# A change to a kernel

A Trainium2 kernel in raw Bass. Each change is traced through the code before it is run; then its result is given, and at the end why.

## The inputs

From the reference program:

~~~python
D_MODEL = 1024
BATCH = 1
SEQ = 512
DEPTH = 1
CHUNK = 64
SB_BLOCK = 128
SB_HEADS = 8
SB_HEAD_DIM = 64
SB_WIDTH = SB_HEADS * SB_HEAD_DIM
RET_HEADS = 8
RET_QK_DIM = 64
RET_V_DIM = 128
RET_QK_WIDTH = RET_HEADS * RET_QK_DIM
RET_V_WIDTH = RET_HEADS * RET_V_DIM
IN_COLS = 3 * SB_WIDTH + 2 * RET_QK_WIDTH + 2 * RET_V_WIDTH
N_BRANCHES = 2
ROPE_BASE = 10000.0
N_GROUPS = 4
EXPERTS_PER_GROUP = 4
N_EXPERTS = N_GROUPS * EXPERTS_PER_GROUP
TOP_K_IN_GROUP = 2
D_FF_EXPERT = 512
EPS = 1e-6
HEAD_DIM = 64
MIX_WIDTH = D_MODEL
N_HEADS_A = (MIX_WIDTH // 2) // HEAD_DIM
N_HEADS_B = (MIX_WIDTH // 2) // HEAD_DIM
D_NOPE = HEAD_DIM
D_ROPE = HEAD_DIM // 2
KV_RANK = 2 * HEAD_DIM
V_DIM = HEAD_DIM
IDX_HEADS = 8
IDX_DIM = HEAD_DIM
TOPK_MAX = 256
Q_BLOCK = 128
DILATED_PATTERNS = ((128, 1), (512, 4), (2048, 16))
CROSS_HEADS = 4
CROSS_HEAD_DIM = D_MODEL // CROSS_HEADS
MEM_TOKENS = 256
D_FF = 4 * D_MODEL
ROPE_THETA = 10000.0
NORM_EPS = 1e-6
_drawn_inputs = setup_inputs
def setup_inputs(seed=0):
    out = dict(first_inputs(seed))
    for name, value in second_inputs(seed + 1).items():
        if name != "x":
            out[name + "_2"] = value
    return out
def setup_inputs(seed=0):
    import zlib
    import numpy as np
    out = dict(_drawn_inputs(seed))
    spreads = {}
    factors = {'b_gate': 3.686,
     'ret_norm_g': 3.066,
     'b_group_router': 3.861,
     'b_expert_router': 4.508,
     'norm_mix_g_2': 3.004,
     'kv_norm_g_2': 8.0,
     'norm_cross_g_2': 8.0,
     'norm_mem_g_2': 8.0,
     'norm_mlp_g_2': 9.664,
     'norm_final_g_2': 7.425}
    for name, (base, spread) in spreads.items():
        noise = np.random.default_rng([zlib.crc32(name.encode()), seed]).standard_normal(out[name].shape)
        drawn = base * np.exp(spread * noise) if base else spread * noise
        out[name] = __import__('jax').numpy.asarray(drawn.astype(out[name].dtype))
    for name, factor in factors.items():
        out[name] = (out[name] * factor).astype(out[name].dtype)
    return out
~~~

## The kernel

This version passes the check below. Parts that the changes do not touch are left out, as marked.

~~~python
import numpy as np
import concourse.bass as bass
from concourse import mybir
F32 = mybir.dt.float32
FR = mybir.dt.float32r
I32 = mybir.dt.int32
U32 = mybir.dt.uint32
ACT = mybir.ActivationFunctionType
ALU = mybir.AluOpType
AX = mybir.AxisListType
P = 128
D = 1024
# ... lines 13 to 29 left out
RING = 2
# ... lines 31 to 44 left out
LAYERS = [("sb_q", 2), ("sb_k", 2), ("sb_v", 2), ("ret_v", 4), ("ret_q", 2), ("ret_k", 2),
          ("gate_sb", 4), ("sb_out", 2), ("ret_g", 4), ("gate_ret", 4), ("ret_out", 4), ("out", 4),
          ("k_mem", 4),
# ... lines 48 to 52 left out
FIRST_CHUNK, FIRST_TILE = {}, {}
_c = _t = 0
for _name, _n in LAYERS:
    FIRST_CHUNK[_name], FIRST_TILE[_name] = _c, _t
# ... lines 57 to 60 left out
def build(nc, d):
# ... lines 62 to 66 left out
    raw = [at(f"raw{b}", 8 * b, [P, CHUNK_COLS]) for b in range(RING)]
    w_hi = [at(f"w_hi{b}", 16 + 8 * b, [P, CHUNK_COLS], FR) for b in range(RING)]
    w_lo = [at(f"w_lo{b}", 32 + 8 * b, [P, CHUNK_COLS], FR) for b in range(RING)]
# ... lines 70 to 78 left out
    before = at("before", 130, [P, P])
# ... lines 80 to 88 left out
    raw_landed = [sem(f"raw_landed{b}") for b in range(RING)]
    hi_ready = sem("hi_ready")
    lo_ready = sem("lo_ready")
# ... lines 92 to 94 left out
    def load_chunk(sp, c, i=0):
        if isinstance(c, int) and c >= N_CHUNKS:
            return
        if c >= RING:
            sp.wait_ge(lo_ready, c - 1 + RING * i)
        sp.dma_start(raw[c % RING][:, :], d["w_dense"][c + RING * i]).then_inc(raw_landed[c % RING], 16)
    def split_hi(act, c, tiles_before, i=0, ti=0):
        if c >= N_CHUNKS:
            return
        if c >= RING:
            act.wait_ge(tile_done, tiles_before + ti)
        act.wait_ge(raw_landed[c % RING], 16 * (c // RING + 1) + 16 * i)
        act.activation(w_hi[c % RING][:, :], raw[c % RING][:, :], ACT.Copy).then_inc(hi_ready, 1)
    def split_lo(pool, c, i=0):
        if c >= N_CHUNKS:
            return
        pool.wait_ge(hi_ready, c + 1 + RING * i)
        pool.tensor_tensor(w_lo[c % RING][:, :], raw[c % RING][:, :], w_hi[c % RING][:, :].bitcast(F32),
                           ALU.subtract).then_inc(lo_ready, 1)
# ... lines 114 to 124 left out
    def dense_sync(sp, name, after=None):
        n, k = turns(name)
        c0 = FIRST_CHUNK[name]
# ... lines 128 to 133 left out
    def dense_pool(pool, name, after=None, halves_first=False, splits=2):
        n, k = turns(name)
        c0 = FIRST_CHUNK[name]
        def body(i):
            for b in range(k):
                if after and not halves_first:
                    after(pool, i, b)
                if b < splits:
                    split_lo(pool, c0 + 2 + b, i)
# ... lines 143 to 145 left out
    def dense_act(act, name, evac=None, hooks=None, ahead=True, tile_hooks=None, splits=2):
        n, k = turns(name)
        c0, t0, per = FIRST_CHUNK[name], FIRST_TILE[name], per_chunk(name)
# ... lines 149 to 186 left out
    def dense_pe(pe, name, ah, al, n_tok=S, kts=KT, hooks=None,
                 norm=None, tile_hooks=None, by_parts=False, step_hooks=None, together=False):
        n, k = turns(name)
        c0, t0, per = FIRST_CHUNK[name], FIRST_TILE[name], per_chunk(name)
        def body(i):
            for b in range(k):
                slot = (c0 + b) % RING
                wh = w_hi[slot][:, :].rearrange("p (m k n) -> p m k n", k=kts, n=P)
                wl = w_lo[slot][:, :].rearrange("p (m k n) -> p m k n", k=kts, n=P)
                if not by_parts or b or i:
                    pe.wait_ge(lo_ready, c0 + b + 1 + k * i)
# ... lines 198 to 201 left out
                for m, kt in steps:
# ... lines 203 to 208 left out
                    if norm and j == 0 and not (by_parts and i):
                        norm.wait_split(pe, kt + 1)
# ... lines 211 to 223 left out
    def dense_rows(pe, name, ah, al, hooks=None, norm=None):
        c0, t0 = FIRST_CHUNK[name], FIRST_TILE[name]
        for b in range(2):
            slot = (c0 + b) % RING
            wh, wl = (w[slot][:, :].rearrange("p (k n) -> p k n", n=S) for w in (w_hi, w_lo))
            pe.wait_ge(lo_ready, c0 + b + 1)
            for m in range(TB):
# ... lines 231 to 233 left out
                for k in range(4):
                    kt = 4 * b + k
                    if norm and m == 0:
                        norm.wait_split(pe, kt + 1)
# ... lines 238 to 246 left out
    class Norm:
# ... lines 248 to 275 left out
            self.vector_split(dve)
        def act_sum(self, act, arrived, meanwhile=None, root=True):
            if root:
                self.warm_up(act)
            for kt in range(KT):
                arrived(act, kt)
                self.square(act, kt)
            if meanwhile:
                meanwhile()
            if root:
                self.act_root(act)
        def warm_up(self, act):
            act.activation(warm[:, :], col("eps"), ACT.Sqrt)
        def square(self, act, kt):
            if kt >= len(self.sq):
                act.wait_ge(n_added, (KT - 1) * self.u + max(1, kt - len(self.sq)))
            act.activation(self.sq[kt % len(self.sq)][:, :], self.x[:, kt, :], ACT.Square).then_inc(n_squared, 1)
        def act_root(self, act):
            act.wait_ge(n_summed, self.u + 1)
            act.activation(self.rms[:, :], psum[:, self.bank, 0:self.n], ACT.Sqrt, scale=1.0 / D, bias=col("eps"))\
               .then_inc(n_rooted, 1)
        def act_split(self, act):
            if self.hi is not None:
                for kt in range(KT):
                    act.wait_ge(n_scaled, KT * self.a + kt + 1)
                    act.activation(self.hi[:, kt, :], self.y[kt % 3][:, :], ACT.Copy).then_inc(n_high, 1)
        def vector_sum(self, dve, arrived, invert=True):
            arrived(dve, KT - 1)
            for kt in range(1, KT):
                self.add_square(dve, kt)
            if invert:
                self.vector_invert(dve)
        def add_square(self, dve, kt):
            dve.wait_ge(n_squared, KT * self.u + kt + 1)
            if kt == 1:
                a, b = self.sq[:2]
            else:
                a, b = self.sum, self.sq[kt % len(self.sq)]
                dve.wait_ge(n_added, (KT - 1) * self.u + kt - 1)
            dve.tensor_tensor(self.sum[:, :], a[:, :], b[:, :], ALU.add).then_inc(n_added, 1)
        def vector_invert(self, dve):
            dve.wait_ge(n_rooted, self.u + 1)
            dve.reciprocal(self.rstd[:, :], self.rms[:, :]).then_inc(n_inverted, 1)
        def vector_split(self, dve, ready=None, between=None):
            if ready:
                ready()
            else:
                dve.wait_ge(n_inverted, self.u + 1)
            def low(kt):
                dve.wait_ge(n_high, self.s + kt + 1)
                dve.tensor_tensor(self.lo[:, kt, :], self.y[kt % 3][:, :], self.hi[:, kt, :].bitcast(F32),
                                  ALU.subtract).then_inc(n_low, 1)
            for kt in range(KT):
                if self.hi is not None and kt >= 3:
                    dve.wait_ge(n_low, self.s + kt - 2)
                y = self.y[kt % 3][:, :] if self.hi is not None else self.out[:, kt, :]
                dve.scalar_tensor_tensor(out=y, in0=self.x[:, kt, :], scalar=self.gain_of(kt), in1=self.rstd[:, :],
                                         op0=ALU.mult, op1=ALU.mult).then_inc(n_scaled, 1)
                if self.hi is not None and kt >= 1:
                    low(kt - 1)
                if between:
                    between(kt)
            if self.hi is not None:
                low(KT - 1)
        def high_gained(self, act, kt):
            act.activation(self.hi[:, kt, :], self.x[:, kt, :], ACT.Copy, scale=self.gain_of(kt)).then_inc(n_high, 1)
        def low_gained(self, dve, kt):
            dve.wait_ge(n_high, self.s + kt + 1)
            dve.scalar_tensor_tensor(out=self.lo[:, kt, :], in0=self.x[:, kt, :], scalar=self.gain_of(kt),
                                     in1=self.hi[:, kt, :].bitcast(F32), op0=ALU.mult, op1=ALU.subtract)\
               .then_inc(n_low, 1)
        def wait_inverted(self, eng):
            eng.wait_ge(n_inverted, self.u + 1)
        def pe(self, pe):
            pe.wait_ge(n_added, (KT - 1) * (self.u + 1))
            pe.matmul(psum[:, self.bank, 0:self.n], ones[:, :], self.sum[:, :], start=True, stop=True)\
              .then_inc(n_summed, 1)
    dve_step = sem("dve_step")
    steps = {"dve": 0}
    def link(dve, ins):
# ... lines 356 to 362 stand in the diff
            dve.wait_ge(tile_done, t0 + t + 1)
            dve.tensor_tensor(res[:, t, :], res[:, t, :], psum[:, (t0 + t) % 4, :], ALU.add).then_inc(bank_free, 1)
            if norm and t >= 1 and norm.hi is not None:
                norm.low_gained(dve, t - 1)
            if norm and t == KT - 1 and norm.hi is not None:
# ... lines 368 to 373 stand in the diff
                norm.vector_invert(dve)
    def residual_act(act, name, norm, root=True, gained=None, square_first=False):
        c0, t0 = FIRST_CHUNK[name], FIRST_TILE[name]
        norm.warm_up(act)
        for t in range(KT):
            if t % 2 == 1 and t < KT - 1:
                split_hi(act, c0 + 2 + t // 2, t0 + t + 1)
            act.wait_ge(bank_free, t0 + t + 5)
            if gained:
                gained(t)
            if t == KT - 1 and square_first:
                norm.square(act, t)
                split_hi(act, c0 + 2 + t // 2, t0 + t + 1)
                continue
            if t == KT - 1:
                split_hi(act, c0 + 2 + t // 2, t0 + t + 1)
            norm.square(act, t)
        if root:
            norm.act_root(act)
    sb_q = at("sb_q", 144, [P, 4, S])
    sb_k = at("sb_k", 152, [P, 4, S])
    sb_v = at("sb_v", 160, [P, TB, S])
    x_landed = [sem(f"x_landed{g}") for g in range(4)]
    norm1 = Norm("norm1", res, "mix", 152, hi=x_hi, lo=x_lo, bank=4, more_sq=(144, 146, 148, 150, 164, 166))
    u_hi = at("x_gained_hi", 168, [P, KT, S], FR)
    u_lo = at("x_gained_lo", 184, [P, KT, S], FR)
    u_high, u_low = sem("x_gained_high"), sem("x_gained_low")
    first_landed, first_high_done, first_low_done = sem("first_landed"), sem("first_high"), sem("first_low")
    first_w = d["w_dense"][0].rearrange("p (m k n) -> p m k n", k=KT, n=P)
    def by_k(t):
        return t[:, :].rearrange("p (m k n) -> p m k n", k=KT, n=P)
    CONSTS = [("ident", ident), ("neg_tri", neg_tri), ("before", before), ("cos64", cos64), ("sin64", sin64)]
    cols_landed = sem("cols_landed")
    tri_r, minus_r, ident_r = (at(n, 140 + i / 2, [P, P], FR) for i, n in enumerate(("neg_tri_r", "neg_ones_r", "ident_r")))
    hide_r = at("hide_r", 141.5, [P, 2, P], FR)
    rounded = sem("tables_rounded")
    N_CONSTS = 16 * len(CONSTS)
    fills = sem("fills")
    def norm_qkv_sync(sp):
        sp.dma_start(cols[:, :], d["cols"]).then_inc(cols_landed, 16)
        for g in range(4):
            if g == 0:
                sp.dma_start(by_k(raw[0])[:, :, 0:4, :], first_w[:, :, 0:4, :]).then_inc(first_landed, 16)
            if g == 2:
                sp.dma_start(by_k(raw[0])[:, :, 4:KT, :], first_w[:, :, 4:KT, :]).then_inc(raw_landed[0], 16)
            sp.dma_start(res[:, 2 * g:2 * g + 2, :], d["x"][:, 2 * g:2 * g + 2, :]).then_inc(x_landed[g], 16)
        load_chunk(sp, 1)
        load_chunk(sp, 2)
        for name, tile in CONSTS:
            sp.dma_start(tile[:, :], d[name]).then_inc(consts_landed, 16)
        load_chunk(sp, 3)
        for name in ("sb_q", "sb_k"):
            dense_sync(sp, name)
        sp.wait_ge(bank_free, FIRST_TILE["sb_k"] + 4 + 4)
        for g in range(2):
            other_rows(sp, g)
        dense_sync(sp, "sb_v")
    def norm_qkv_gpsimd(pool):
        pool.memset(ones[:, :], 1.0).then_inc(fills, 1)
        pool.memset(neg_ones[:, :], -1.0).then_inc(fills, 1)
        pool.wait_ge(lo_ready, 2)
        for name in ("sb_q", "sb_k", "sb_v"):
            dense_pool(pool, name)
    def norm_qkv_vector(dve):
        dve.wait_ge(cols_landed, 16)
        def first_low(part, high, low):
            dve.wait_ge(high, 1)
            k4 = slice(4 * part, 4 * part + 4)
            dve.tensor_tensor(by_k(w_lo[0])[:, :, k4, :], by_k(raw[0])[:, :, k4, :],
                              by_k(w_hi[0])[:, :, k4, :].bitcast(F32), ALU.subtract).then_inc(low, 1)
        def x_low(kt):
            dve.wait_ge(u_high, kt + 1)
            dve.scalar_tensor_tensor(out=u_lo[:, kt, :], in0=res[:, kt, :], scalar=col("mix", kt),
                                     in1=u_hi[:, kt, :].bitcast(F32), op0=ALU.mult, op1=ALU.subtract).then_inc(u_low, 1)
        def query(j):
            dve.wait_ge(tile_done, FIRST_TILE["sb_q"] + j + 1)
            dve.scalar_tensor_tensor(out=sb_q[:, j, :], in0=psum[:, (FIRST_TILE["sb_q"] + j) % 4, :],
                                     scalar=HD ** -0.5, in1=norm1.rstd[:, :], op0=ALU.mult, op1=ALU.mult)\
               .then_inc(bank_free, 1)
        def key(j):
# ... lines 454 to 459 left out
        first_low(1, hi_ready, lo_ready)
# ... lines 461 to 464 left out
        split_lo(dve, 1)
# ... lines 466 to 485 left out
    def norm_qkv_scalar(act):
# ... lines 487 to 502 left out
        act.wait_ge(raw_landed[0], 16)
# ... lines 504 to 521 left out
    def norm_qkv_tensor(pe):
# ... lines 523 to 525 left out
        class FirstParts:
            def wait_split(self, pe, n):
# ... lines 528 to 530 left out
                if n == 5:
                    pe.wait_ge(lo_ready, 1)
        dense_pe(pe, "sb_q", u_hi, u_lo, norm=FirstParts(), by_parts=True, tile_hooks={2: lambda: norm1.pe(pe)})
        dense_pe(pe, "sb_k", u_hi, u_lo)
        dense_rows(pe, "sb_v", x_hi, x_lo, norm=norm1)
# ... lines 536 to 547 left out
    V_C, V_T = FIRST_CHUNK["ret_v"], FIRST_TILE["ret_v"]
# ... lines 549 to 565 left out
    def sticks_tensor(pe):
        def ret_v_tile(j):
            b, m = j // 4, j % 4
            wh = w_hi[(V_C + b) % RING][:, :].rearrange("p (m k n) -> p m k n", k=KT, n=P)
            wl = w_lo[(V_C + b) % RING][:, :].rearrange("p (m k n) -> p m k n", k=KT, n=P)
            if m == 0:
                pe.wait_ge(lo_ready, V_C + b + 1)
# ... lines 573 to 802 left out
    def gate_sync(sp):
        for name in names3:
            to = {"ret_q": ret_q, "ret_k": ret_k}.get(name)
            if name == "ret_v":
                for b in range(4):
# ... lines 808 to 810 left out
                    load_chunk(sp, FIRST_CHUNK[name] + 4 + b)
# ... lines 812 to 834 left out
    def gate_tensor(pe):
# ... lines 836 to 838 left out
        dense_pe(pe, "sb_out", y_hi, y_lo, kts=4, norm=Parts(y_low))
# ... lines 840 to 903 left out
              .then_inc(rm_done, 1)
        scores(0)
        for h in range(HEADS):
            values(h)
            if h % 2 == 0 and h + 2 < HEADS:
                scores(h // 2 + 1)
            if h >= 1:
                mean_square(h - 1)
        mean_square(HEADS - 1)
    def retention_norm(dve, h):
        dve.wait_ge(rr_done, h + 1)
        dve.reciprocal(ret_rms[h][:, :], ret_rms[h][:, :]).then_inc(ri_done, 1)
        dve.wait_ge(ri_done, h + 1)
        dve.scalar_tensor_tensor(out=ret_y[:, h, :], in0=ret_y[:, h, :], scalar=col("ret", h),
                                 in1=ret_rms[h][:, :], op0=ALU.mult, op1=ALU.mult).then_inc(ry_done, 1)
    def retention_vector(dve):
        def decayed(h):
            dve.wait_ge(rs_done, h // 2 + 1)
            dve.wait_ge(r_landed[DECAY_AT[h]], 16 * DECAY_NTH[h])
            if h >= 3:
                dve.wait_ge(rv_done, h - 2)
            for j in range(TB):
                o, n = span(j)
                ins = dve.tensor_tensor(prod[h % 3][:, o:o + n], pair_scores(h, o, n), dec[DECAY_AT[h]][:, 0:n], ALU.mult)
                if h == 0 and j < TB - 1:
                    ins.then_inc(first_block, 1)
            ins.then_inc(rp_done, 1)
        for h in range(4):
            decayed(h)
        decayed(4)
        decayed(5)
        retention_norm(dve, 0)
        decayed(6)
        decayed(7)
        for h in range(1, HEADS - HEADS_NORMED_LATE):
            retention_norm(dve, h)
    def retention_scalar(act):
        norm_mem.warm_up(act)
        for h in range(HEADS + 1):
            if h < HEADS:
                act.wait_ge(rv_done, h + 1)
                act.activation(ret_y[:, h, :], psum[:, 5 + h % 3, :], ACT.Copy).then_inc(rc_done, 1)
                if h >= 2:
                    act.wait_ge(rm_done, h - 1)
                act.activation(ret_sq[h % 2][:, :], psum[:, 5 + h % 3, :], ACT.Square).then_inc(rsq_done, 1)
            if h >= 1:
                act.wait_ge(rm_done, h)
                act.activation(ret_rms[h - 1][:, :], psum[:, 5 + (h - 1) % 3, :], ACT.Sqrt, scale=1.0 / RV,
                               bias=col("eps")).then_inc(rr_done, 1)
    g_tmp = [at(f"g_tmp{b}", 144 + 2 * b, [P, S]) for b in range(4)]
    gate2 = at("gate2", 190, [P, KT, S])
    m_tmp = [at(f"m_tmp{b}", 152 + 2 * b, [P, S]) for b in range(4)]
    g_mul, g_hi, g_lo, m_add, m_hi, m_lo = (
        sem("mix_" + n) for n in ("gated", "gated_high", "gated_low", "sum", "high", "low"))
    mem = at("mem", 176, [P, KT, MEM])
    mem_landed = sem("mem_landed")
    m_high = at("mem_hi", 88, [P, KT, MEM], FR)
    m_low = at("mem_lo", 104, [P, KT, MEM], FR)
    m_rows = [nc.dram_tensor(f"mem_rows_{n}", [P, KT, MEM], F32).ap() for n in ("hi", "lo")]
    m_stored = sem("mem_rows_stored")
    norm_mem = Norm("norm_mem", mem, "mem", 184, n_tok=MEM, hi=m_high, lo=m_low, bank=7, rstd_kb=140, y_kb=141)
    norm2 = Norm("norm2", res, "ffn", 184, deferred=True)
    hn = at("hn", 144, [P, KT, S])
    hn_ready = sem("hn_ready")
    names5 = ("ret_g", "gate_ret", "ret_out", "out")
    def mix_sync(sp):
        sp.wait_ge(rv_done, HEADS)
        sp.dma_start(mem[:, :, :], d["mem"]).then_inc(mem_landed, 16)
        for name in names5[:-1]:
            dense_sync(sp, name)
        sp.wait_ge(m_lo, KT)
        for t, n in ((w_router[:, :, :], "w_router"), (b_router[:, :], "b_router"), (ranks[:, :], "ranks"),
                     (firsts[:, :], "firsts"), (dest[:, :], "dest"), (list_rows[:, :], "empty")):
            sp.dma_start(t, d[n]).then_inc(r_in, 16)
        for c in range(3):
            load_chunk(sp, FIRST_CHUNK["k_mem"] + c)
            if c == 0:
                norm_mem.wait_split(sp)
                sp.dma_start(m_rows[0], m_high[:, :, :].bitcast(F32)).then_inc(m_stored, 16)
                sp.dma_start(m_rows[1], m_low[:, :, :].bitcast(F32)).then_inc(m_stored, 16)
# ... lines 984 to 991 stand in the diff
            act.wait_ge(g_mul, t + 1)
            act.activation(y_hi[:, t, :], g_tmp[t % 4][:, :], ACT.Copy).then_inc(g_hi, 1)
        act.wait_ge(bank_free, t0 + 4)
        for t in range(KT):
            act.wait_ge(tile_done, t0 + t + 1)
            if t >= 4:
                act.wait_ge(g_lo, t - 3)
            act.activation(g_tmp[t % 4][:, :], psum[:, (t0 + t) % 4, :], ACT.Silu).then_inc(bank_free, 1)
            if t % 2 == 1:
                split_hi(act, c0 + 2 + t // 2, t0 + t + 1)
            if t >= 1:
                high(t - 1)
        high(KT - 1)
        norm_mem.act_sum(act, lambda e, kt: e.wait_ge(mem_landed, 16), root=False)
        dense_act(act, "gate_ret", lambda e, i, j, bank: e.activation(
            gate2[:, bass.ds(4 * i + j, 1), :], psum[:, bank:bank + 1, :], ACT.Sigmoid,
            bias=cols[:, bass.ds(4 * i + j + COLS["bgate"] + KT, 1)]).then_inc(bank_free, 1))
        norm_mem.act_root(act)
        t0, c0 = FIRST_TILE["ret_out"], FIRST_CHUNK["ret_out"]
        for t in range(KT):
            act.wait_ge(m_add, t + 1)
            act.activation(x_hi[:, t, :], mix[:, t, :], ACT.Copy).then_inc(m_hi, 1)
            if t % 2 == 1:
                split_hi(act, c0 + 2 + t // 2, t0 + t + 1)
        norm_mem.act_split(act)
        residual_act(act, "out", norm2, root=False, gained=lambda t: act.activation(
            hn[:, t, :], res[:, t, :], ACT.Copy, scale=col("ffn", t)).then_inc(hn_ready, 1), square_first=True)
    def mix_vector(dve):
        t0 = FIRST_TILE["ret_g"]
        def gated_low(t):
            dve.wait_ge(g_hi, t + 1)
            dve.tensor_tensor(y_lo[:, t, :], g_tmp[t % 4][:, :], y_hi[:, t, :].bitcast(F32), ALU.subtract)\
               .then_inc(g_lo, 1)
        for t in range(KT):
            dve.wait_ge(bank_free, t0 + t + 5)
            dve.wait_ge(ry_done, t + 1)
            dve.tensor_tensor(g_tmp[t % 4][:, :], g_tmp[t % 4][:, :], ret_y[:, t, :], ALU.mult).then_inc(g_mul, 1)
            if t >= 1:
                gated_low(t - 1)
            if t < HEADS_NORMED_LATE:
                retention_norm(dve, HEADS - HEADS_NORMED_LATE + t)
        gated_low(KT - 1)
        norm_mem.vector_sum(dve, lambda e, kt: None, invert=False)
        norm_mem.vector_invert(dve)
        t0 = FIRST_TILE["ret_out"]
        dve.wait_ge(bank_free, t0 + 4)
        def mix_low(t):
            dve.wait_ge(m_hi, t + 1)
            dve.tensor_tensor(x_lo[:, t, :], mix[:, t, :], x_hi[:, t, :].bitcast(F32), ALU.subtract).then_inc(m_lo, 1)
        for t in range(KT):
            dve.wait_ge(tile_done, t0 + t + 1)
            if t >= 4:
                dve.wait_ge(m_add, t - 3)
            dve.tensor_tensor(m_tmp[t % 4][:, :], psum[:, (t0 + t) % 4, :], gate2[:, t, :], ALU.mult)\
               .then_inc(bank_free, 1)
            dve.wait_ge(bank_free, t0 + t + 5)
            dve.tensor_tensor(mix[:, t, :], mix[:, t, :], m_tmp[t % 4][:, :], ALU.add).then_inc(m_add, 1)
            if t >= 1:
                mix_low(t - 1)
        mix_low(KT - 1)
# ... lines 1052 to 1058 stand in the diff
        pe.wait_ge(rr_done, HEADS)
        norm_mem.pe(pe)
        dense_pe(pe, "ret_out", y_hi, y_lo, norm=Parts(g_lo))
        dense_pe(pe, "out", x_hi, x_lo, norm=Parts(m_lo))
    LISTS = NE * TB + 4
    hn_rows = nc.dram_tensor("hn_rows", [S, D], F32).ap()
    expert_rows = nc.dram_tensor("expert_rows", [2 * S + P, D], F32).ap()
    list_rows = at("list_rows", 139, [P, LISTS], I32)
    list_tokens = at("list_tokens", 139.28125, [P, LISTS], I32)
    row_col = [at(f"row_col{b}", 139.5625 + b / 32, [P, 1], I32) for b in range(2)]
    token_col = [at(f"token_col{b}", 139.625 + b / 32, [P, 1], I32) for b in range(2)]
    rounds_i = at("rounds_i", 139.6875, [P, 1], I32)
    gates2 = at("expert_gates", 139.75, [P, 2, TB])
    hn_tok = [at(f"hn_tok{q}", kb, [P, D]) for q, kb in enumerate((160, 164, 96, 100))]
    w_router = at("w_router", 168, [P, KT, NR_WIDE])
    _small = [170.0]
    def small(name, shape, dt=F32):
        t = at("r_" + name, _small[0], shape, dt)
        _small[0] += (int(np.prod(shape[1:])) * 4 + 31) // 32 * 32 / 1024
        return t
    b_router, ranks, firsts, dest = (small(n, [P, w]) for n, w in (("bias", NR), ("ranks", NR), ("firsts", P + TB),
                                                                   ("dest", 2 * TB)))
    four_sums = small("four_sums", [P, NR_WIDE])
    tok_rms, tok_rstd = small("rms", [P, TB]), small("rstd", [P, TB])
    lg, gmax, gdif, gexp, gsum, pg = (small(n, [P, TB] + s) for n, s in (
        ("logits", [NR]), ("gmax", []), ("gdif", [NG]), ("gexp", [NG]), ("gsum", []), ("pgroup", [])))
    geq, gord, gtop, goh, gpen = (small(n, [P, TB] + s) for n, s in (
        ("geq", [NG]), ("gord", [NG]), ("gtop", []), ("gone", [NG]), ("gpen", [NG])))
    ml, eeq, eord, etop = (small(n, [P, TB] + s) for n, s in (("masked", [NE]), ("eeq", [NE]), ("eord", [NE]), ("etop", [])))
    best = small("best", [P, 2, TB])
    eoh = small("eone", [P, 2, TB, NE])
    both = small("both", [P, TB, NE])
    edif, eexp, eden, einv = (small(n, [P, TB]) for n in ("edif", "eexp", "eden", "einv"))
    pick = small("pick", [P, 2, TB, NE])
    rank, window, w1, slot = (small(n, [P, 2, TB]) for n in ("rank", "window", "w1", "slot"))
    tagged, in_window = small("tagged", [P, 2, TB, NE]), small("in_window", [P, 2 * TB, TB])
    lists_f = small("lists", [P, NE * TB])
    lg_t = at("r_logits_t", 194, [P, S])
    slot_hot = at("r_slot_hot", 184, [P, 2 * TB, P])
    list_hot = at("r_list_hot", 204, [P, 2 * TB, TB, NE])
    cmax, rounds = small("cmax", [P, 1]), small("rounds", [P, 1])
    lgt_done, lgt_read = sem("route_logits_t"), sem("route_logits_t_read")
    r_in, lg_done, tr_done, tr_read, hn_stored, gdif_done, gexp_done, edif_done, eexp_done, both_done, rank_done, \
        hot_done, lists_done = (sem("route_" + n) for n in (
            "in", "logits", "transposed", "rows_read", "rows_stored", "gdif", "gexp", "edif", "eexp", "both", "ranks",
            "one_hot", "lists"))
    RAW_KB = (48, 56, 64, 72, 188, 196, 16, 24, 32, 40, 80, 88)
    HI_KB = (144, 152, 96, 104)
    ring = [at(f"moe_w{s}", RAW_KB[s], [P, CHUNK_COLS]) for s in range(MOE_RING)]
    ring_lo = [at(f"moe_lo{s}", RAW_KB[s], [P, CHUNK_COLS], FR) for s in range(MOE_RING)]
    ring_hi = [at(f"moe_hi{s}", HI_KB[s], [P, CHUNK_COLS], FR) for s in range(MOE_HI)]
    xg = [at(f"moe_x{b}", 176 + 4 * b, [P, D]) for b in range(2)]
    moe_landed = [sem(f"moe_landed{s}") for s in range(MOE_RING // 2)]
    xg_landed = [sem(f"moe_x_landed{b}") for b in range(2)]
    col_done, wait_seen, tokens_ready = sem("moe_column"), sem("moe_wait_seen"), sem("route_tokens")
    def gather(pool, n, b):
        columns = 2 * n + b + 3 if isinstance(n, int) else 4 * (n - 2) + 2 * b + 8
        pool.tensor_copy(token_col[b][:, :], list_tokens[:, bass.ds(2 * n + b, 1)]).then_inc(col_done, 1)
        pool.wait_ge(col_done, columns)
        pool.sem_inc(wait_seen, 1)
        pool.indirect_dma_start(
            out=xg[b][:, :], out_offset=None, in_=hn_rows,
            in_offset=bass.IndirectOffsetOnAxis(ap=token_col[b][:, :].bitcast(U32), axis=0),
            bounds_check=S - 1, oob_is_err=False)\
            .then_inc(xg_landed[b], 16)
    def wide(ap, shape, axis):
        return ap.unsqueeze(axis).to_broadcast(shape)
    kc_out = at("k_mem", 80, [P, KT, MEM])
    kc_rows = nc.dram_tensor("k_mem_rows", [P, KT, MEM], F32).ap()
    kv_moved = sem("kv_moved")
    xt_hi = [at(f"moe_xt_hi{b}", 160 + 4 * b, [P, KT, P], FR) for b in range(2)]
    xt_lo = [at(f"moe_xt_lo{b}", 8 + 4 * b, [P, KT, P], FR) for b in range(2)]
    hid = [at(f"moe_h{b}", 140 + 2 * b, [P, FF]) for b in range(2)]
    hidt_hi = [at(f"moe_ht_hi{b}", 168 + 2 * b, [P, FF // P, P], FR) for b in range(2)]
    hidt_lo = [at(f"moe_ht_lo{b}", 172 + 2 * b, [P, FF // P, P], FR) for b in range(2)]
    yo = [at(f"moe_y{b}", 4 * b, [P, D]) for b in range(2)]
    y_stored = [sem(f"moe_y_stored{b}") for b in range(2)]
    tr = [sem(f"moe_x_transposed{b}") for b in range(2)]
    tr_high = sem("moe_x_high")
    tr_ev = [sem(f"moe_x_low{b}") for b in range(2)]
# ... lines 1139 to 1170 left out
    def route_sync(sp):
        sp.wait_ge(tile_done, FIRST_TILE["out"] + KT)
        for c in range(MOE_AHEAD):
            if c == 4:
                load_chunk(sp, FIRST_CHUNK["k_mem"] + 3)
# ... lines 1176 to 1181 left out
    def route_tensor(pe):
# ... lines 1183 to 1189 left out
        def mean_squares():
            pe.wait_ge(n_added, (KT - 1) * (norm2.u + 1))
            for q in range(TB):
                mm = pe.matmul(psum[:, 6, q * P:(q + 1) * P], norm2.sum[:, q * P:(q + 1) * P], ones[:, :],
                               start=(q == 0), stop=(q == TB - 1), skip_group_check=True)
            mm.then_inc(n_summed, 1)
        def logits_by_token():
            pe.wait_ge(lgt_read, 1)
            pe.wait_ge(n_rooted, norm2.u + 1)
# ... lines 1199 to 1231 left out
        dense_pe(pe, "k_mem", m_high, m_low, n_tok=MEM, norm=norm_mem,
# ... lines 1233 to 1235 left out
        pe.wait_ge(bank_free, FIRST_TILE["k_mem"] + KT + 4)
    def route_scalar(act):
# ... lines 1238 to 1250 left out
        t0, c0 = FIRST_TILE["k_mem"], FIRST_CHUNK["k_mem"]
# ... lines 1252 to 1256 left out
        act.wait_ge(n_summed, norm2.u + 1)
# ... lines 1258 to 1260 left out
        norm2.wait_inverted(act)
# ... lines 1262 to 1285 left out
    def route_vector(dve):
# ... lines 1287 to 1292 left out
        dve.wait_ge(n_rooted, norm2.u + 1)
        dve.reciprocal(tok_rstd[:, :], tok_rms[:, :]).then_inc(n_inverted, 1)
        norm2.wait_inverted(dve)
# ... lines 1296 to 1317 left out
        dve.wait_ge(lo_ready, FIRST_CHUNK["k_mem"] + 1)
        split_lo(dve, FIRST_CHUNK["k_mem"] + 1)
# ... lines 1320 to 1348 left out
        split_lo(dve, FIRST_CHUNK["k_mem"] + 2)
# ... lines 1350 to 1362 left out
        split_lo(dve, FIRST_CHUNK["k_mem"] + 3)
        moe_low_chunk(dve, 0, 0)
        dve.wait_ge(lo_ready, FIRST_CHUNK["k_mem"] + 4)
# ... lines 1366 to 1605 left out
    def combine_sync(sp):
        for q in range(TB):
# ... lines 1608 to 1610 left out
            if q >= 2:
                load_chunk(sp, FIRST_CHUNK["keys"] + q - 2)
    def combine_vector(dve):
# ... lines 1614 to 1650 left out
        split_lo(dve, FIRST_CHUNK["keys"])
# ... lines 1652 to 1664 left out
    def combine_gpsimd(pool):
        pool.wait_ge(xq_low, TB)
        pool.wait_ge(lo_ready, FIRST_CHUNK["keys"] + 1)
        split_lo(pool, FIRST_CHUNK["keys"] + 1)
    def combine_scalar(act):
# ... lines 1670 to 1698 left out
        split_hi(act, FIRST_CHUNK["keys"], FIRST_TILE["keys"])
# ... lines 1700 to 1703 left out
        split_hi(act, FIRST_CHUNK["keys"] + 1, FIRST_TILE["keys"])
# ... lines 1705 to 1708 left out
        norm2.warm_up(act)
# ... lines 1710 to 1777 left out
    KEYS_C, KEYS_T = FIRST_CHUNK["keys"], FIRST_TILE["keys"]
# ... lines 1779 to 1794 left out
        for to, of, n in KEY_SWAPS:
# ... lines 1796 to 1820 left out
    def project_gpsimd(pool):
# ... lines 1822 to 1824 left out
        split_lo(pool, KEYS_C + 2)
# ... lines 1826 to 1832 left out
        pool.wait_ge(lo_ready, FIRST_CHUNK["q_idx"] + 4)
# ... lines 1834 to 1840 left out
        split_lo(pool, FIRST_CHUNK["q_nope"] + 2)
# ... lines 1842 to 1849 left out
        split_lo(pool, FIRST_CHUNK["q_nope"] + 3)
# ... lines 1851 to 1962 left out
    def project_tensor(pe):
# ... lines 1964 to 1967 left out
        def keys(m, half):
            slot = KEYS_C % RING
# ... lines 1970 to 1978 left out
        pe.wait_ge(lo_ready, KEYS_C + 1)
# ... lines 1980 to 2054 left out
    def attend_tensor(pe):
# ... lines 2056 to 2130 left out
        dense_pe(pe, "out2", y_hi, y_lo, norm=Parts(av_low, COUNTED), together=True,
# ... lines 2132 to 2200 left out
    def attend_scalar(act):
# ... lines 2202 to 2222 left out
        for k in range(A_HEADS + 2):
            if k == 4:
                split_hi(act, FIRST_CHUNK["out2"] + 1, FIRST_TILE["out2"])
# ... lines 2226 to 2233 left out
    def attend_gpsimd(pool):
# ... lines 2235 to 2241 left out
        split_lo(pool, FIRST_CHUNK["out2"] + 1)
# ... lines 2243 to 2297 left out
    def cross_stage_vector(dve):
# ... lines 2299 to 2302 left out
        add_residual(dve, "out2", norm_cross)
# ... lines 2304 to 2339 left out
        add_residual(dve, "o_cross", norm_mlp)
    def cross_stage_tensor(pe):
# ... lines 2342 to 2375 left out
        dense_pe(pe, "q_cross", x_hi, x_lo, norm=norm_cross,
# ... lines 2377 to 2386 left out
        dense_pe(pe, "o_cross", y_hi, y_lo, norm=Parts(cv_low))
# ... lines 2388 to 2409 left out
    def mlp_gpsimd(pool):
        for name in ORDER[:-1]:
            dense_pool(pool, name)
        for b in range(RING):
            split_lo(pool, FIRST_CHUNK[LAST] + 2 + b)
    def mlp_scalar(act):
        for name in ORDER:
            t0, c0, g = FIRST_TILE[name], FIRST_CHUNK[name], int(name[-1])
# ... lines 2418 to 2442 left out
    def mlp_vector(dve):
# ... lines 2444 to 2449 left out
        for name in ORDER:
# ... lines 2451 to 2468 left out
            elif name != LAST:
                add_residual(dve, name)
# ... lines 2471 to 2486 left out
    def mlp_tensor(pe):
        for name in ORDER:
            g = int(name[-1])
            if name[:2] == "up":
                dense_pe(pe, name, x_hi, x_lo, norm=norm_mlp if g == 0 else None,
                         hooks={0: lambda: norm_mlp.pe(pe)} if g == 0 else None)
            else:
                dense_pe(pe, name, f_hi[g % 2], f_lo[g % 2], norm=Parts(f_low, KT * g))
# ... lines 2495 to 2589 left out
def _layout(v):
# ... lines 2591 to 2600 left out
    parts = {
# ... lines 2602 to 2611 left out
        "out2": a["w_out_2"][0], "q_cross": a["w_q_cross_2"][0], "k_mem": wkv[:, :D],
# ... lines 2613 to 2692 left out
~~~

## The check

Each version is built for the chip and then run in the instruction-level simulator with its race detector on. The run must end, and the outputs must be finite and agree with the reference within bounds. A version can fail by a data race, a semaphore race, a deadlock, NaN or inf, wrong values, a read of memory that it has not written, or a refusal by the build. The simulator fills memory that was never written with NaN and refuses most reads of bytes that still belong to an earlier tile.

## Change 1, to the kernel above

~~~diff
--- before.py
+++ after.py
@@ -356,7 +356,7 @@
         steps["dve"] += 1
         ins.then_inc(dve_step, 1)
         dve.wait_ge(dve_step, steps["dve"])
-    def add_residual(dve, name, norm=None, invert=True):
+    def add_residual(dve, name, norm=None, invert=True, low_parts=False):
         t0 = FIRST_TILE[name]
         dve.wait_ge(bank_free, t0 + 4)
         for t in range(KT):
@@ -368,6 +368,8 @@
                 norm.low_gained(dve, t)
             if norm and t >= 2:
                 norm.add_square(dve, t - 1)
+            if low_parts and t in (1, 3):
+                split_lo(dve, FIRST_CHUNK[name] + 2 + t // 2)
         if norm:
             norm.add_square(dve, KT - 1)
             if invert:
@@ -984,8 +986,8 @@
     def mix_gpsimd(pool):
         for name in names5[:-1]:
             dense_pool(pool, name)
-        for c in range(FIRST_CHUNK["out"] + 2, FIRST_CHUNK["k_mem"] + 1):
-            split_lo(pool, c)
+        pool.wait_ge(lo_ready, FIRST_CHUNK["k_mem"])
+        split_lo(pool, FIRST_CHUNK["k_mem"])
     def mix_scalar(act):
         t0, c0 = FIRST_TILE["ret_g"], FIRST_CHUNK["ret_g"]
         def high(t):
@@ -1052,7 +1054,7 @@
         norm_mem.vector_split(dve)
         dve.wait_ge(m_lo, KT)
         dve.tensor_reduce(four_sums[:, :], ident[:, :].rearrange("p (g n) -> p n g", n=NR_WIDE), AX.X, ALU.add)
-        add_residual(dve, "out", norm2, invert=False)
+        add_residual(dve, "out", norm2, invert=False, low_parts=True)
     def mix_tensor(pe):
         dense_pe(pe, "ret_g", x_hi, x_lo)
         dense_pe(pe, "gate_ret", x_hi, x_lo)
~~~

### Trace

1. The diff, in order.
   - `add_residual` gains `low_parts=False`.
   - Its loop, with the flag on, calls `split_lo(dve, FIRST_CHUNK[name] + 2 + t // 2)` at t = 1 and t = 3. This touches `raw`, `w_hi`, `w_lo`, `hi_ready` and `lo_ready`.
   - `mix_gpsimd` drops its three-chunk loop, waits for `lo_ready` and splits only the first `k_mem` chunk.
   - `mix_vector` passes `low_parts=True` for "out".

2. Chunk coverage. Let C be `FIRST_CHUNK["out"]` and T its first tile. "out" has 4 chunks, so `k_mem` starts at C+4. The old loop covered C+2, C+3, C+4. Now DVE takes C+2 (t = 1) and C+3 (t = 3), and Pool takes C+4. The chunks C and C+1 still come from `dense_pool(pool, "ret_out")`, which splits at `c0 + 2 + b`. No chunk is lost or doubled.

3. Operands. DVE subtracts SBUF tensors with the same shapes and bitcast as before; `split_lo(dve, 1)` is the same form. No address is new and no space is added.

4. Can DVE block forever? At t = 1 it has added tile T+1, then waits `hi_ready >= C+3`. In `residual_act`, t = 1 issues `split_hi(act, c0 + 2, t0 + 2)` before its `bank_free` wait; it needs `tile_done >= T+2`, already met, and the raw landing. That load waits `lo_ready >= C+1`, the split of chunk C. At t = 3 DVE waits `hi_ready >= C+4`. ScalarE reaches that split after `square(2)`, whose tightest wait is `n_added` 1 past the base, supplied by DVE's `add_square(1)` at t = 2. DVE's own `add_square(2)` needs that same square, which comes earlier on ScalarE. No cycle shows.

5. Are slots reused safely? `w_lo[C % 2]` held chunk C. `split_hi` of C+2 waits `tile_done >= T+2`, and 8 tiles over 4 chunks give 2 per chunk, so chunk C is finished with. DVE follows through `hi_ready`. At t = 3 the same holds with T+4 for C+1. The buffers are protected.

6. Now `lo_ready` as a count. Formerly one engine, Pool, made the increments for C+1 and C+2, in program order. Now Pool makes C+1 and DVE makes C+2. Does anything order the first before the second? DVE's waits before its split at t = 1 are `tile_done >= T+2` and `hi_ready >= C+3`. The tiles T and T+1 read chunk C, for which PE waits `lo_ready >= C+1`, leaving the split of C+1 out. PE waits `lo_ready >= C+2` only at the next `b`, after the second tile. `hi_ready` C+3 shows that ScalarE has finished C+1's high part, not that Pool has consumed it.

7. Another route might be the load. `load_chunk(sp, C+2)` waits `lo_ready >= C+1`, again only chunk C. `load_chunk(C+3)` does wait for C+2, but DVE at t = 1 does not depend on it. `dve.wait_ge(m_lo, KT)`, `n_high` and `n_squared` are fed by DVE and ScalarE, and what these two have waited for by then does not include Pool's split of C+1. The question stays open in the bad direction.

8. Values: with chunk C split, `lo_ready` is C+1. If Pool's C+1 is still running and DVE ends C+2, the count becomes C+2. PE's `wait_ge(lo_ready, c0 + b + 1)` for b = 1 then passes with `w_lo[(C+1) % 2]` unfinished, and so may the load of C+3 into that raw slot. The Trainium skill's overview says engines run in parallel and synchronise only by semaphores, so Pool being earlier in practice is no order.

9. Other shared users of this count state the handover: `pool.wait_ge(lo_ready, 2)` after DVE's early splits, and `dve.wait_ge(lo_ready, FIRST_CHUNK["k_mem"] + 1)` before the next DVE split. The return handover here has `pool.wait_ge(lo_ready, FIRST_CHUNK["k_mem"])`, i.e. C+4, which orders C+3 before Pool's C+4. DVE's C+2 before C+3 is on one queue and C+3 follows `tile_done >= T+4`, past PE's C+2 wait. Only the handover from Pool to DVE at C+2 is bare.

10. Weighing. Coverage, buffers and progress close. The fault is that DVE's increment for C+2 is unordered with Pool's for C+1, so a wait for C+2 can be met by either. On likely timing Pool finishes during chunk C's matmuls, so values would be right, but the detector should report the semaphore. The forecast is a semaphore race on `lo_ready`.

Verdict before the run: it fails with a semaphore race (chance of passing: 7 in 100).

### Result

The version failed with a semaphore race.

~~~text
SemaphoreRace: DVE (I-4060) increments semaphore 103:lo_ready from 34 to 35 and is not ordered after SP (I-11656)'s wait for it >= 34, which can be met by Pool (I-1388) (incremented it to 34) and also by this update: on hardware the wait may pass after either.
~~~

## Trying a fix

Step 6 found it, with step 8 naming the load. C is 32: Pool's split of chunk 33 gives 34, DVE's `split_lo` of chunk 34 gives 35, and SP's wait for 34 is `load_chunk` of chunk 35. A `lo_ready` wait on DVE supplies the missing order.

~~~diff
--- before.py
+++ after.py
@@ -370,4 +370,5 @@
                 norm.add_square(dve, t - 1)
             if low_parts and t in (1, 3):
+                dve.wait_ge(lo_ready, FIRST_CHUNK[name] + 2 + t // 2)
                 split_lo(dve, FIRST_CHUNK[name] + 2 + t // 2)
         if norm:
~~~

At t = 1 DVE waits for 34, so its increment follows Pool's, which the SP and PE waits for 34 count. At t = 3 it waits for its own 35. Pool's split of chunk 33 needs only ScalarE's high part, issued before `residual_act`, and nothing from this residual loop, so no cycle should form. No address or increment changes. The left-out hooks are the remaining risk, and a small one. Chance of passing: 93 in 100.

The patched version passed the check.

The pass confirms that DVE's wait for Pool's count closes the race, and the check found no second fault behind it; the patched version was not run on a chip. The patch cures the fault and keeps the change. It gives up only DVE's freedom to split chunk 34 before Pool finishes chunk 33. The wait at t = 3 is for DVE's own earlier increment. The handover to Pool already has its wait.

## Why change 1 failed

An increment that a wait did not count is safe when it is ordered after that wait, or after the increments that the wait counted. The direct `lo_ready` wait supplies the second order. Before the change Pool did both splits, so its program order protected the count.

On hardware the values could be wrong if Pool lags: the Trainium skill's overview says engines synchronise only through semaphores.

The trace in hindsight. The forecast of the trace was right. Steps 6 to 8 decided it: step 6 finds no order between the two increments, step 7 finds none through the loads, and step 8 names both waits that could pass early.

Step 5's "The buffers are protected" reaches too far: it covers `w_lo` against PE's reads, while `raw[1]` can be overwritten early, as step 8 then says. Step 4's "`n_added` 1 past the base" holds whatever the left-out length of `norm2.sq`: at `kt` = 2, `max(1, kt - len(self.sq))` is 1 wherever the wait applies. The pass of the patched version shows that the DVE and ScalarE order does not deadlock in the simulator.

Step 9's view of the return handover holds too: the patched version leaves `pool.wait_ge(lo_ready, FIRST_CHUNK["k_mem"])` as it was, and the checker accepted it.

To carry over. When a split that increments a shared counting semaphore moves to another engine, check each wait that does not count its increment: the increment must be ordered after that wait, or after the increments that the wait counts, because a wait on the count cannot tell whose increment met it. Where neither order holds, one cure is to let the new engine wait for the previous engine's count before it splits; the readiness of the data alone does not give it.
